# A change to a kernel

A Trainium2 kernel in Tile for eight cores. Each change is traced through the code before it is run; then its result is given, and at the end why.

## The inputs

From the reference program:

~~~python
D_MODEL = 1024
BATCH = 1
SEQ = 256
DEPTH = 2
GRID_W = 64
CTX_LEN = 256
N_MIXERS = 2
N_HEADS = 16
N_KV_HEADS = 4
HEAD_DIM = D_MODEL // N_HEADS
GROUP = N_HEADS // N_KV_HEADS
Q_DIM = N_HEADS * HEAD_DIM
KV_DIM = N_KV_HEADS * HEAD_DIM
WINDOW = 128
BLOCK = 128
ROPE_THETA = 10000.0
ROPE_QUARTER = HEAD_DIM // 4
CONV_WIDTH = 3
D_FF = 2816
N_MOD = 9
RMS_EPS = 1e-6
NEG_INF = -1e30
HALF_STEP = 0.5
kernel_name = 'hybrid_shortconv_swa_macaron_dit'
_drawn_inputs = setup_float32
def setup_float32(seed: int = 0) -> dict:
    key = jax.random.key(0)
    ks = jax.random.split(key, 16)
    n_conv = (DEPTH + 1) // N_MIXERS
    n_attn = DEPTH // N_MIXERS
    def w(k, shape, fan_in, gain=1.0):
        return gain * fan_in ** -0.5 * jax.random.normal(k, shape, jnp.float32)
    return {
        'x': jax.random.normal(ks[0], (BATCH, SEQ, D_MODEL), jnp.float32),
        'c': jax.random.normal(ks[1], (BATCH, D_MODEL), jnp.float32),
        'ctx': jax.random.normal(ks[2], (BATCH, CTX_LEN, D_MODEL), jnp.float32),
        'c_ctx': jax.random.normal(ks[3], (D_MODEL,), jnp.float32),
        'w_mod': w(ks[4], (DEPTH, D_MODEL, N_MOD * D_MODEL), D_MODEL, 0.5),
        'b_mod': 0.02 * jax.random.normal(ks[5], (DEPTH, N_MOD * D_MODEL), jnp.float32),
        'norm_g': 1.0 + 0.05 * jax.random.normal(ks[6], (DEPTH, 6, D_MODEL), jnp.float32),
        'ffn_w_gu': w(ks[7], (DEPTH, 2, D_MODEL, 2 * D_FF), D_MODEL),
        'ffn_w_down': w(ks[8], (DEPTH, 2, D_FF, D_MODEL), D_FF),
        'conv_w_in': w(ks[9], (n_conv, D_MODEL, 3 * D_MODEL), D_MODEL),
        'conv_w': w(ks[10], (n_conv, CONV_WIDTH, D_MODEL), CONV_WIDTH),
        'conv_w_out': w(ks[11], (n_conv, D_MODEL, D_MODEL), D_MODEL),
        'attn_w_qkv': w(ks[12], (n_attn, D_MODEL, Q_DIM + 2 * KV_DIM), D_MODEL),
        'attn_w_o': w(ks[13], (n_attn, Q_DIM, D_MODEL), Q_DIM),
        'attn_sink': 0.5 * jax.random.normal(ks[14], (n_attn, N_HEADS), jnp.float32),
    }
def setup_float32(seed=0):
    import zlib
    import numpy as np
    out = dict(_drawn_inputs(seed))
    spreads = {}
    factors = {'attn_sink': 8.0}
    for name, (base, spread) in spreads.items():
        noise = np.random.default_rng([zlib.crc32(name.encode()), seed]).standard_normal(out[name].shape)
        drawn = base * np.exp(spread * noise) if base else spread * noise
        out[name] = __import__('jax').numpy.asarray(drawn.astype(out[name].dtype))
    for name, factor in factors.items():
        out[name] = (out[name] * factor).astype(out[name].dtype)
    return out
def setup_inputs():
    return {k: jnp.asarray(v).astype(jnp.bfloat16) for k, v in setup_float32(0).items()}
~~~

## The kernel

This version passes the check below. Parts that the changes do not touch are left out, as marked.

~~~python
import heapq
import ml_dtypes
import numpy as np
from concourse import bass, mybir
bf = mybir.dt.bfloat16
f32 = mybir.dt.float32
AF = mybir.ActivationFunctionType
ALU = mybir.AluOpType
AX = mybir.AxisListType
ET = mybir.EngineType
D = 1024
KT = 8
T = 256
TS = 128
OT = 16
FF = 2816
FFC = 352
GROUPS = [list(range(8))]
FT = [(0, 128), (128, 128), (256, 96)]
NEG = -1e30
LAB = {}
QSCALE = 64**-0.5
NSEMS = 50
BONUS = (1.0, 0.7, 0.3, 0.0)
ROUNDS = 300
SEED = 0
AHEAD = 2.5
FILL0 = 5.0
STARTS = [(a, b) for a in (0.0, 4.0, 8.0, 12.0, 16.0) for b in (0.0, 10.0, 20.0, 30.0)]
def input_shard_spec():
    a = ("core_a", "core_b", "hbm")
    return {
        "c": (None, a),
        "c_ctx": (a,),
        "w_mod": (None, a, None),
        "ffn_w_down": (None, None, a, None),
        "conv_w": (None, None, a),
        "conv_w_out": (None, a, None),
        "attn_w_o": (None, a, None),
        "attn_sink": (None, a),
    }
def _tables():
    pos = np.arange(T)
    row, col = (pos // 64).astype(np.float32), (pos % 64).astype(np.float32)
    inv = (10000.0 ** (-np.arange(16, dtype=np.float32) / 16)).astype(np.float32)
    cos = np.zeros((128, T), np.float32)
    sin = np.zeros((128, T), np.float32)
    rot = np.zeros((128, 128), np.float32)
    for p in range(128):
        d = p % 64
        a, h, i = d // 32, (d % 32) // 16, d % 16
        ang = (row if a == 0 else col) * inv[i]
        cos[p], sin[p] = np.cos(ang), np.sin(ang)
        rot[p, p + 16 if h == 0 else p - 16] = -1.0 if h == 0 else 1.0
    q = np.arange(128)[:, None]
    j = np.arange(128)[None, :]
    m0 = np.where(j > q, NEG, 0.0)
    m1 = np.where(j < q, NEG, 0.0)
    b = ml_dtypes.bfloat16
    ca = np.stack([np.eye(128), np.ones((128, 128))], 1).astype(b)
    cb = np.stack([rot.T, m0, m1, m0.T, m1.T], 1).astype(b)
    return np.ascontiguousarray(ca), np.ascontiguousarray(cb), np.ascontiguousarray(np.stack([cos, sin], 1))
def region(ap):
    st = ap.ap
    ps, pn = st[0]
    sz = mybir.dt.size(ap.dtype)
    if str(ap.space) not in ("SB", "PSUM") and "SB" not in str(ap.space) and "PSUM" not in str(ap.space):
        return None
    p0, lo = divmod(ap.offset, ps)
    hi = lo + sum((n - 1) * s for s, n in st[1:]) + 1
    name = p0 // 128 or ap.tensor.name
    if "PSUM" in str(ap.space):
        lo, hi, sz = 0, 2048, 1
    return (name, p0 % 128, p0 % 128 + pn, lo * sz, hi * sz)
def free(ap):
    n = 1
    for _, c in ap.ap[1:]:
        n *= c
    return n
class Op:
    __slots__ = ("alts", "eng", "fn", "dur", "lat", "preds", "succs", "prio", "start", "end", "idx", "inst", "kind", "bonus", "bl", "vts", "extra", "ready", "grp", "ahead")
    def __init__(self, alts, lat, kind):
        self.alts, self.lat, self.kind = alts, lat, kind
        self.dur = min(d for _, _, d in alts)
        self.preds, self.succs, self.vts = set(), [], set()
        self.inst = None
class Recorder:
    def __init__(self):
        self.ops = []
        self.acc = {}
        self.bonus = None
        self.grp = None
        self.rings = {}
        self.vt = {}
    def add(self, alts, outs, ins, lat, kind="op", after=(), extra=0.0):
        op = Op(alts, lat, kind)
        op.idx, op.bonus, op.extra, op.grp = len(self.ops), self.bonus, extra, self.grp
        self.ops.append(op)
        LAB[op.idx] = (outs[0].tensor.name if outs else '?')
        op.preds.update(after)
        for aps, wr in ((ins, False), (outs, True)):
            for ap in aps:
                r = region(ap)
                if r is None:
                    continue
                if r[0] in self.vt:
                    op.vts.add(r[0])
                lst = self.acc.setdefault(r[0], [])
                keep = []
                for rr, w, o in lst:
                    hit = rr[1] < r[2] and r[1] < rr[2] and rr[3] < r[4] and r[3] < rr[4]
                    if hit and (wr or w) and o is not op:
                        op.preds.add(o)
                    inside = hit and rr[1] >= r[1] and rr[2] <= r[2] and rr[3] >= r[3] and rr[4] <= r[4]
                    if not (wr and inside and o is not op):
                        keep.append((rr, w, o))
                keep.append((r, wr, op))
                self.acc[r[0]] = keep
        return op
    def prepare(self):
        for o in self.ops:
            for p in o.preds:
                p.succs.append(o)
        for o in reversed(self.ops):
            o.bl = o.dur + max([o.lat + s.bl for s in o.succs], default=0.0)
            o.ahead = {}
            for s in o.succs:
                for w, d in s.ahead.items():
                    if d + o.dur + o.lat < AHEAD:
                        o.ahead[w] = max(o.ahead.get(w, 0.0), d + o.dur + o.lat)
                if s.kind == "wire":
                    o.ahead[s.idx] = max(o.ahead.get(s.idx, 0.0), o.dur + o.lat)
    def rank(self, lead, edge):
        for o in reversed(self.ops):
            if o.bonus is None:
                o.prio = 1e4 - o.extra if o.extra else o.dur + max([o.lat + s.prio for s in o.succs], default=0.0)
            else:
                o.prio = o.bl + lead * o.bonus + (edge if o.grp and o.grp[2] else 0.0)
    def backward(self):
        ops = self.ops
        nsucc = {o: len(o.succs) for o in ops}
        engines = sorted({o.eng for o in ops})
        pend = {e: [] for e in engines}
        avail = {e: [] for e in engines}
        freet = dict.fromkeys(engines, 0.0)
        rt = {}
        for o in ops:
            if nsucc[o] == 0:
                heapq.heappush(pend[o.eng], (0.0, -o.idx, o))
        left = len(ops)
        while left:
            t, e = min((freet[x] if avail[x] else max(freet[x], pend[x][0][0]), x) for x in engines if avail[x] or pend[x])
            while pend[e] and pend[e][0][0] <= t + 1e-9:
                o = heapq.heappop(pend[e])[2]
                heapq.heappush(avail[e], (-o.end, -o.idx, o))
            o = heapq.heappop(avail[e])[2]
            freet[e] = t + o.dur
            o.prio = 1e4 - o.extra if o.extra else t + o.dur
            left -= 1
            for p in o.preds:
                nsucc[p] -= 1
                rt[p] = max(rt.get(p, 0.0), t + o.dur + (0.0 if o.kind == "pe" and p.kind == "pe" else p.lat))
                if nsucc[p] == 0:
                    heapq.heappush(pend[p.eng], (rt[p], -p.idx, p))
    def schedule(self, est):
        ops = self.ops
        npred = {o: len(o.preds) for o in ops}
        ready_t = {}
        engines = sorted({e for o in ops for e, _, _ in o.alts})
        pend = {e: [] for e in engines}
        avail = {e: [] for e in engines}
        freet = dict.fromkeys(engines, 0.0)
        freet["DMA"] = 1.15
# ... lines 174 to 182 left out
        def push(o, t):
            for e, _, _ in o.alts:
                heapq.heappush(pend[e], (t, o.idx, o))
        def acquire(o, t):
            want = [v for v in o.vts if v not in assign]
            picks = []
            for v in want:
                key = self.vt[v]
                free = [(x[0], i) for i, x in enumerate(slots[key]) if x[1] and (key, i) not in picks]
                if not free:
                    return key
# ... lines 194 to 197 left out
                picks.append((key, max(fit)[1]))
            for v, (key, i) in zip(want, picks):
                slots[key][i][1] = False
                assign[v] = i
# ... lines 202 to 207 left out
        wires = {}
        while len(order) < len(ops):
            best = None
            for e in engines:
                while avail[e] and avail[e][0][1] in taken:
                    heapq.heappop(avail[e])
                while pend[e] and pend[e][0][1] in taken:
                    heapq.heappop(pend[e])
                if avail[e]:
# ... lines 217 to 219 left out
                else:
                    continue
                if best is None or t < best[0]:
                    best = (t, e)
            if best is None:
                return 1e9, None, None, None
            t, e = best
            while pend[e] and pend[e][0][0] <= t + 1e-9:
                _, i, o = heapq.heappop(pend[e])
                if i not in taken:
# ... lines 230 to 234 left out
            fn, dur = next((f, d) for x, f, d in o.alts if x == e)
            if len(o.alts) > 1 and (o.idx, e) not in deferred:
                deferred.add((o.idx, e))
                oe, of, od = next(a for a in o.alts if a[0] != e)
                if t < max(freet[oe], o.ready) + od < t + dur + (0.3 if e == "DVE" and not o.bonus else -0.02):
                    heapq.heappush(pend[e], (max(freet[oe], o.ready) + od, o.idx, o))
                    freet[e] = max(freet[e], t)
                    continue
            if o.kind == "load" and wires and not o.extra:
                hit = [wt for w, wt in wires.items() if t < wt < t + dur - 0.1 and ops[w].prio > o.prio]
                if hit:
                    heapq.heappush(pend[e], (min(hit) + 0.02, o.idx, o))
# ... lines 247 to 258 left out
            o.eng, o.fn, o.dur = e, fn, dur
            o.start, o.end = t, t + dur
            freet[e] = o.end
            order.append(o)
            wires.pop(o.idx, None)
            for w, d in o.ahead.items():
                wires[w] = max(wires.get(w, 0.0), t + d)
            for v in o.vts:
                users[v] -= 1
                vend[v] = max(vend.get(v, 0.0), o.end + o.lat)
                if users[v] == 0:
                    key = self.vt[v]
# ... lines 271 to 274 left out
            for s in o.succs:
                npred[s] -= 1
                ready_t[s] = max(ready_t.get(s, 0.0), o.end + (0.0 if o.kind == "pe" and s.kind == "pe" else o.lat))
                if npred[s] == 0:
                    s.ready = ready_t[s]
                    push(s, ready_t[s])
        order.sort(key=lambda o: (o.start, o.idx))
        return max(o.end for o in order), order, dict(assign), {o.idx: o.ready for o in ops if o.kind == "wire"}
class K:
    def __init__(self, tc, ins, outs):
        self.tc, self.nc, self.ins, self.out = tc, tc.nc, ins, outs[0]
        self.tiles, self.rings, self.assign = {}, {}, None
        self.nsem = 0
    def _dve(self, fn, outs, ins, n, fast=1):
        return self.R.add([("DVE", fn, 0.062 + n / 960.0 / fast)], outs, ins, 0.13)
    @staticmethod
    def _fast(aps, k):
        return k if all(a.dtype == bf and "PSUM" not in str(a.space) for a in aps) else 1
    def tt(self, out, a, b, op):
        v = self.nc.vector
        return self._dve(lambda: v.tensor_tensor(out=out, in0=a, in1=b, op=op), [out], [a, b], free(out), self._fast([out, a, b], 2))
    def ts(self, out, a, s1, op0, s2=None, op1=None):
        v = self.nc.vector
        kw = {} if op1 is None else dict(op1=op1)
        ex = [s for s in (s1, s2) if hasattr(s, "ap")]
        return self._dve(lambda: v.tensor_scalar(out=out, in0=a, scalar1=s1, scalar2=s2, op0=op0, **kw), [out], [a, *ex], free(out), self._fast([out, a], 4))
    def stt(self, out, a, s, b, op0, op1, accum=None):
        v = self.nc.vector
        ex = [s] if hasattr(s, "ap") else []
        kw = {} if accum is None else dict(accum_out=accum)
        return self._dve(
            lambda: v.scalar_tensor_tensor(out=out, in0=a, scalar=s, in1=b, op0=op0, op1=op1, **kw),
            [out] + ([] if accum is None else [accum]), [a, b, *ex], free(out) + (60 if ex else 0),
        )
    def cp(self, out, a, flex=False):
        v, sc = self.nc.vector, self.nc.scalar
        alts = [("DVE", lambda: v.tensor_copy(out, a), 0.062 + free(out) / 960.0 / self._fast([out, a], 4))]
        if flex:
            alts.append(("ACT", lambda: sc.activation(out, a, AF.Copy), 0.055 + free(out) / 1200.0))
        return self.R.add(alts, [out], [a], 0.14)
    def affine(self, out, a, s1, s2):
        v, sc = self.nc.vector, self.nc.scalar
        alts = [
            ("DVE", lambda: v.tensor_scalar(out=out, in0=a, scalar1=s1, scalar2=s2, op0=ALU.mult, op1=ALU.add), 0.2 + free(out) / 960.0 / self._fast([out, a], 4)),
            ("ACT", lambda: sc.activation(out, a, AF.Identity, scale=s1, bias=s2), 0.28 + free(out) / 1200.0),
        ]
        return self.R.add(alts, [out], [a, s1, s2], 0.14)
    def red(self, out, a, op, axis):
        v = self.nc.vector
        return self._dve(lambda: v.tensor_reduce(out=out, in_=a, axis=axis, op=op), [out], [a], free(a))
    def memset(self, out, val):
        v = self.nc.vector
        return self._dve(lambda: v.memset(out, val), [out], [], free(out))
    def act(self, out, a, func, scale=1.0, bias=0.0, accum=None):
        s = self.nc.scalar
        ex = [x for x in (scale, bias) if hasattr(x, "ap")]
        kw = {} if accum is None else dict(accum_out=accum)
        if func != AF.Copy:
            kw["bias"] = bias
        return self.R.add(
            [("ACT", lambda: s.activation(out, a, func, scale=scale, **kw), (0.055 if func in (AF.Copy, AF.Square) else 0.095) + free(out) / 1200.0 + 0.07 * len(ex) + (0.1 if accum is not None else 0))],
            [out] + ([] if accum is None else [accum]), [a, *ex], 0.15,
        )
    def mm(self, lst, after=None):
        t = self.nc.tensor
        def fn():
            for o, l, r, s, e in lst:
                i = t.matmul(o, l, r, start=s, stop=e)
            return i
        dur = sum(max(0.027, free(r) / 1950.0) for _, _, r, _, _ in lst)
        ins = [x for m in lst for x in (m[1], m[2])] + [m[0] for m in lst if not m[3]]
        return self.R.add([("PE", fn, dur)], [m[0] for m in lst], ins, 0.17, "pe", after=() if after is None else (after,))
    def tr(self, lst):
        t = self.nc.tensor
        def fn():
            for o, a, i in lst:
                r = t.transpose(o, a, i)
            return r
        dur = sum(max(0.03, free(o) / 1950.0) for o, _, _ in lst)
        return self.R.add([("PE", fn, dur)], [m[0] for m in lst], [x for m in lst for x in m[1:]], 0.17, "pe")
    def ld(self, out, in_, extra=0.0):
        if self.first:
            self.first += 1
            extra = self.first
        n = self.nc
        by = 1
        for _, c in out.ap:
            by *= c
        by *= mybir.dt.size(out.dtype)
        run = in_.ap[-1][1] * mybir.dt.size(out.dtype)
        dur = by / 332e3 * (2.0 if run < 512 else 1.0)
        dur = max(0.37, dur)
        return self.R.add([("DMA", lambda: n.sync.dma_start(out, in_), dur)], [out], [], 1.0, "load", extra=extra)
    def bcast(self, out, in_, extra=0.0, **kw):
        by = 1
        for _, c in in_.ap:
            by *= c
        by *= mybir.dt.size(in_.dtype) * (8 if "repeat" in kw else 1)
        def fn():
            sem = self.cc.sems[self.nsem]
            self.nsem += 1
            n = self.cc.remote_dma_broadcast_einops(out, in_, remote_sem=sem, **kw)
            self.cc.wait_inc(sem, n, acquire=[out])
        a = self.R.add([("POOL", fn, 0.05)], [out], [in_], 0.5, "send")
        return self.R.add([("DMA", None, by / 360e3)], [out], [in_], 0.3, "wire", after=[a], extra=extra)
    def T(self, pool, shape, dt, name):
        if name not in self.tiles:
            self.tiles[name] = pool.tile(shape, dt, name=name)
        return self.tiles[name]
    def ring(self, pool, key, shape, dt, n):
        if key not in self.rings:
            self.rings[key] = [pool.tile(shape, dt, name=f"{key}_{i}") for i in range(n)]
        self.nvt += 1
        name = self.nvt
        self.R.rings[key] = n
        self.R.vt[name] = key
        if self.assign is not None:
            return self.rings[key][self.assign.get(name, 0)]
        t = self.rings[key][0]
        return bass.AP(t.tensor, t.offset + 128 * self.nvt * t.ap[0][0], t.ap)
    def tmp(self, name, shape, dt, n=2):
        return self.ring(self.pa, name, shape, dt, n)
    def psum(self, tag):
        tag = {"dn": "dn"}.get(tag, "g")
        return self.ring(self.pp, tag, [128, 512], f32, 4)
    def run(self):
        tc, nc = self.tc, self.nc
        sb = tc.sbuf_pool
        with sb(name="w", bufs=1) as self.pw, sb(name="comm", bufs=1) as self.pc, sb(name="act", bufs=1) as self.pa, sb(
            name="st", bufs=1
        ) as self.ps, tc.psum_pool(name="psum", bufs=1) as self.pp:
            nc.scalar.preload_act_table_set("natural_log_exp_and_others")
            order = self.plan()
            with tc.collective(replica_groups=GROUPS, shared_outs=self.shared, sems=NSEMS) as self.cc:
                with tc.manual_schedule(engines={ET.PE, ET.DVE, ET.Activation, ET.SP}):
                    self.emit(order)
    def plan(self):
        self.R, self.nvt = Recorder(), 0
        self.record()
        R = self.R
        R.prepare()
        est, best = {}, None
        rng = np.random.RandomState(SEED)
        for i in range(ROUNDS):
            if i < len(STARTS) * 4 and i % 4 == 0:
                R.rank(*STARTS[i // 4])
                est = {}
            elif i:
                if est is None or (i % 10 == 0 and i > 20):
                    for o, (_, e, t0, t1, d) in zip([R.ops[x[0]] for x in best[1]], best[1]):
                        o.eng, o.start, o.end, o.dur = e, t0, t1, d
                    est = best[3]
                R.backward()
                if i > len(STARTS) * 4:
                    w = (0.5, 1.0, 2.0, 4.0)[i % 4]
                    shift = {}
                    for o in R.ops:
                        key = (o.bonus, int(o.start // 10))
                        if key not in shift:
                            shift[key] = rng.randn() * w
                        if not o.extra:
                            o.prio += shift[key] + rng.randn() * 0.2 * w
            end, order, assign, est = R.schedule(est)
            if best is None or end < best[0]:
                best = (end, [(o.idx, o.eng, o.start, o.end, o.dur) for o in order], assign, est)
        _, order, self.assign, _ = best
        vts = {o.idx: o.vts for o in R.ops}
        self.R, self.nvt = Recorder(), 0
        self.record()
        res = []
        for i, e, t0, t1, _ in order:
            o = self.R.ops[i]
            o.fn = next(f for x, f, _ in o.alts if x == e)
            o.start, o.end, o.eng = t0, t1, e
            o.vts, o.dur = vts[i], t1 - t0
            res.append(o)
        return self.fill(res)
    def fill(self, ops):
        held = {}
        for o in ops:
            for v in o.vts:
                a = held.setdefault(v, [o.start, o.end])
                a[0], a[1] = min(a[0], o.start), max(a[1], o.end + o.lat)
        busy = {}
        for v, (a, b) in held.items():
            busy.setdefault((self.R.vt[v], self.assign[v]), []).append((a, b))
        pe = sorted((o for o in ops if o.kind == "pe"), key=lambda o: o.start)
        t, extra = self.ident, []
        stop = max(o.start for o in pe if o.dur > 0.25 and (o.grp or (0, 0, 1))[2] == 0)
        rhs = self.tiles["ca"][:].rearrange("p a f -> p (a f)")
        for x, y in zip(pe, pe[1:]):
            a, b = x.end + 0.05, y.start - 0.25
            if b - a < 0.5 or y.start < FILL0 or x.start >= stop:
                continue
            for key, tiles in self.rings.items():
                if key not in ("g", "dn"):
                    continue
                free_ = [i for i in range(len(tiles)) if all(d < a or c > b + 0.4 for c, d in busy.get((key, i), []))]
                if free_:
                    bank = tiles[free_[0]][:, 0:256]
                    break
            else:
                continue
            n = 0
            while a + 0.14 < b and n < 0.75 * (b - x.end) / 0.14:
                o = Op([("PE", None, 0.13)], 0.17, "pe")
                o.fn = lambda bank=bank: self.nc.tensor.matmul(bank, t, rhs, start=True, stop=True)
                o.eng, o.start, o.end, o.idx, o.dur = "PE", a, a + 0.13, len(ops) + len(extra), 0.13
                extra.append(o)
                a += 0.14
                n += 1
        return sorted(ops + extra, key=lambda o: (o.start, o.idx))
    def emit(self, order):
        ends = []
        dep = mybir.DependencyInfo(mybir.DependencyClass.Sync, mybir.DependencyReason.DATA)
        wires = [o.end for o in order if o.kind == "wire"]
        for o in order:
            self.__dict__.setdefault('OL',[]).append(o)
            if o.fn is None:
                continue
            o.inst = o.fn()
            if o.kind == "load":
                near = any(o.start - 1.0 < w <= o.start + 0.01 for w in wires)
                t = o.start - (1.1 if near else 1.9)
                gate = None
                for e, g in reversed(ends):
                    if e <= t:
                        gate = g
                        break
                if gate is not None and t > 1.0:
                    self.tc.add_manual_dep(o.inst.ins, gate.ins.name, dep, reason="pace loads")
            elif o.kind in ("op", "pe"):
                ends.append((o.end, o.inst))
                ends.sort(key=lambda x: x[0])
    def record(self):
        tc, nc, ins = self.tc, self.nc, self.ins
        if self.assign is None:
            self.pid = nc.sync.partition_id()
            self.pk = nc.sync.snap(self.pid // 2)
            self.tabs = [nc.inline_tensor(t, name=f"tab{i}") for i, t in enumerate(_tables())]
        pid, pk = self.pid, self.pk
        ca_d, cb_d, tr_d = self.tabs
        pw, pc, pa, ps = self.pw, self.pc, self.pa, self.ps
        w = self.w = {}
        for n in (0, 2, 3, 5):
            w["dn", n] = self.T(pw, [128, 3, D], bf, f"dn{n}")
        gu = self.T(pw, [128, 3, KT * 2 * FFC], bf, "gu023")
        for i, n in enumerate((0, 2, 3)):
            w["gu", n] = gu[:, i].rearrange("p (k a f) -> p k a f", k=KT, a=2)
        w["gu", 5] = self.T(pw, [128, KT, 2, FFC], bf, "gu5")
        w["ci"] = self.T(pw, [128, KT, 3, 128], bf, "ci")
        w["co"] = self.T(pw, [128, D], bf, "co")
        w["q"] = self.T(pw, [128, KT, 128], bf, "wq")
        w["k"] = self.T(pw, [128, KT, 2, 64], bf, "wk")
        w["v"] = self.T(pw, [128, KT, 64], bf, "wv")
        w["o"] = self.T(pw, [128, D], bf, "wo")
        ca = self.T(pw, [128, 2, 128], bf, "ca")
        cb = self.T(pw, [128, 5, 128], bf, "cb")
        trg = self.T(pw, [128, 2, T], f32, "trg")
        self.ident, self.ones, self.cb, self.trg = ca[:, 0, :], ca[:, 1, :], cb, trg
        self.wmt = [self.T(pw, [128, 3 * D], bf, f"wm{i}") for i in range(2)]
        c_in = self.T(ps, [128, 2], bf, "c_in")
        brow = self.T(ps, [72, 2, 128], bf, "brow")
        grow = self.T(ps, [48, 2, 128], bf, "grow")
        own_in = [self.T(ps, [2 * OT, D], bf, f"own_in{s}") for s in range(2)]
        xin = self.T(ps, [128, D], bf, "xin")
        cwr = self.T(ps, [3, 128], bf, "cwr")
        self.sink = self.T(ps, [128, 2], bf, "sink")
        self.eps = self.T(ps, [128, 1], f32, "eps")
        gall = self.gall = self.T(pc, [128, 2, 4, KT * TS], bf, "gall")
        self.snd, self.rcv, self.hown = {}, {}, {}
        for u in range(4):
            self.snd[u] = self.T(pc, [128, 8, KT, OT], bf, f"snd{u}")
            for b in range(2):
                self.rcv[u, b] = self.T(pc, [128, 8, KT, OT], bf, f"rcv{u}{b}")
                self.hown[u, b] = self.T(pc, [128, KT, OT], bf, f"hown{u}{b}")
        self.msnd = [self.T(pc, [128, 24, 2], f32, f"ms{i}") for i in range(2)]
        self.mrcv = [self.T(pc, [128, 8, 24, 2], f32, f"mr{i}") for i in range(3)]
        flat = gu[0:16].rearrange("p a f -> p (a f)")
        self.frcv = [flat[:, 8192 * h : 8192 * h + 8192].rearrange("p (r f) -> p r f", r=8) for h in range(2)]
        self.shared = [t[:] for t in [*self.rcv.values(), gall, *self.mrcv, gu]]
        self.cnt = [0] * 4
        self.gv = {}
        self.params = {}
        kr = lambda ap: ap.rearrange("(k p) m -> p k m", p=128)
        ld = self.ld
        self.first = 1
        ld(c_in[:, 0:1], ins["c"][0].unsqueeze(1))
        ld(c_in[:, 1:2], ins["c_ctx"][:].unsqueeze(1))
        nm = ("x", "ctx")
        def ldo(u):
            s, t = u // 2, u % 2
            ld(own_in[s][OT * t : OT * t + OT, :], ins[nm[s]][0, bass.ds(pid * OT + TS * t, OT), :])
        def load_mod(n):
            t = self.wmt[n % 2]
            lo, hi = (0, 2) if n == 0 else (3 * n - 1, min(3 * n + 2, 18))
            for a in range(lo, hi):
                if True:
                    b = a + 1
                    src = ins["w_mod"][a // 9, :, (a % 9) * D : (a % 9) * D + (b - a) * D]
                    ld(t[:, (a - lo) * D : (b - lo) * D], src)
        load_mod(0)
        ld(brow[:], ins["b_mod"].rearrange("l (t p) -> t l p", p=128))
        ld(ca[:], ca_d[:])
        ld(xin[:], ins["x"][0, 0:TS])
        ldo(0)
        ldo(1)
        def load_ffn(n):
            l, j = n // 3, (n % 3) // 2
            for half in range(2):
                for k in range(2):
                    src = kr(ins["ffn_w_gu"][l, j, :, bass.ds(pid * FFC + half * FF, FFC)])
                    ld(w["gu", n][:, 4 * k : 4 * k + 4, half, :], src[:, 4 * k : 4 * k + 4, :])
            src = ins["ffn_w_down"][l, j]
            for f in range(2):
                ld(w["dn", n][:, f, :], src[128 * f : 128 * f + 128])
            ld(w["dn", n][0:96, 2, :], src[256:352])
        ld(grow[:], ins["norm_g"].rearrange("l j (k p) -> (j k) l p", p=128))
        load_ffn(0)
        self.first = 0
        ldo(2)
        ldo(3)
        load_mod(1)
        ld(cwr[:], ins["conv_w"][0])
        for t in range(3):
            for k in range(2):
                ld(w["ci"][:, 4 * k : 4 * k + 4, t, :], kr(ins["conv_w_in"][0, :, bass.ds(pid * 128 + t * D, 128)])[:, 4 * k : 4 * k + 4])
        ld(w["co"][:], ins["conv_w_out"][0])
        self.memset(self.eps[:], 1e-6)
        e1, e2 = self.T(ps, [128, 2], f32, "e1"), self.T(ps, [128, 2], f32, "e2")
        self.cs = self.T(ps, [128, 2], bf, "cs")
        self.act(e1[:], c_in[:], AF.Exp, scale=-1.0)
        self.ts(e1[:], e1[:], 1e18, ALU.min)
        self.act(e2[:], e1[:], AF.Ln, bias=1.0)
        self.act(e1[:], e2[:], AF.Exp, scale=-1.0)
        self.tt(self.cs[:], c_in[:], e1[:], ALU.mult)
        self.bT = self.T(ps, [128, 18, KT], f32, "bT")
        self.gT = self.T(ps, [128, 2, 6, KT], f32, "gT")
        self.cw = self.T(ps, [128, 3], f32, "cw")
        pb = lambda tag: self.psum(tag)[:].bitcast(bf)
        pt = pb("sm")
        self.tr([(pt[:, 72 * l : 72 * l + 72], brow[:, l, :], self.ident[0:72, 0:72]) for l in range(2)])
        self.cp(self.bT[:].rearrange("p j k -> p (j k)"), pt[:, 0:144])
        self.mod_piece(0)
        pt = pb("sm")
        self.tr([(pt[:, 48 * l : 48 * l + 48], grow[:, l, :], self.ident[0:48, 0:48]) for l in range(2)])
        self.cp(self.gT[:].rearrange("p l j k -> p (l j k)"), pt[:, 0:96])
        self.R.bonus = BONUS[0]
        ss, rs = self.T(ps, [128, 1], f32, "ss"), self.T(ps, [128, 1], f32, "rs")
        sq = self.tmp("sq", [128, D], bf, 1)
        self.act(sq[:], xin[:], AF.Square, accum=ss[:])
        self.act(rs[:], ss[:], AF.Ln, scale=1.0 / D, bias=self.eps[:])
        self.act(rs[:], rs[:], AF.Exp, scale=-0.5)
        dg = self.T(self.ps, [128, 128], bf, "dg")
        self.ts(dg[:], self.ident, rs[:], ALU.mult)
        h0 = gall[:, 1, 0].rearrange("p (k t) -> p k t", k=KT)
        for q in range(2):
            pt = self.psum("dn")[:].rearrange("p (k t) -> p k t", t=TS)
            self.mm([(pt[:, k, :], xin[:, 128 * (4 * q + k) : 128 * (4 * q + k) + 128], dg[:], True, True) for k in range(4)])
            self.cp(h0[:, 4 * q : 4 * q + 4, :], pt, flex=True)
        self.xo, self.s0 = {}, {}
        rhs = {0: lambda k: h0[:, k, :]}
        pts = {}
        for s in range(2):
            self.R.bonus = BONUS[2 * s + 1 - s]
            pt = pts[s] = pb("gu")
            self.tr([(pt[:, 32 * k : 32 * k + 32], own_in[s][:, 128 * k : 128 * k + 128], self.ident[0:32, 0:32]) for k in range(KT)])
            for t in (1, 0):
                u = 2 * s + t
                self.xo[u] = self.T(ps, [128, KT, OT], f32, f"xo{u}")
                self.cp(self.xo[u][:], pt[:, 0:256].rearrange("p (k t) -> p k t", k=KT)[:, :, OT * t : OT * t + OT], flex=True)
        self.R.bonus = None
        self.mod_params(0)
        self.R.bonus = BONUS[0]
        A, B = self.params["A", 0], self.params["B", 0]
        for k in range(KT):
            self.affine(h0[:, k, :], h0[:, k, :], A[:, k, 0:1], B[:, k, 0:1])
        for u in (1, 2, 3, 0):
            self.R.bonus = BONUS[u]
            self.sumsq(u)
            if u:
                rhs[u] = self.norm0(u)
        self.R.bonus = None
        pt = pb("sm")
        self.tr([(pt[:, 0:3], cwr[:], self.ident[0:3, 0:3])])
        self.cp(self.cw[:], pt[:, 0:3])
        for n in range(6):
            if n == 1:
                load_ffn(2)
            if n == 2:
                load_ffn(3)
            if n == 3:
                qkv = ins["attn_w_qkv"][0]
                ld(w["q"][:], kr(qkv[:, bass.ds(pid * 128, 128)]))
                ld(w["k"][:, :, 0, :], kr(qkv[:, bass.ds(pk * 64 + 1024, 64)]))
                self.cp(w["k"][:, :, 1, :], w["k"][:, :, 0, :])
                ld(w["v"][:], kr(qkv[:, bass.ds(pk * 64 + 1280, 64)]))
                ld(w["o"][:], ins["attn_w_o"][0])
                ld(trg[:], tr_d[:])
                ld(cb[:], cb_d[:])
                ld(self.sink[:], ins["attn_sink"][0].unsqueeze(0).to_broadcast([128, 2]))
                load_ffn(5)
            self.mod_piece(n + 1)
            self.mod_params(n + 1)
            if n < 5:
                load_mod(n + 2) if n + 2 <= 6 else None
            for u in range(4 if n < 4 else 2):
                self.R.bonus, self.R.grp = BONUS[u], (n, u, 0)
                if n == 1:
                    if u % 2 == 0:
                        self.conv(u // 2, rhs)
                        self.R.grp = (n, u, 0)
                    self.R.bonus, self.R.grp = BONUS[u], (n, u, 0)
                    self.down([(self.cact[u // 2][:, TS * (u % 2) : TS * (u % 2) + TS], 128)], lambda f, m, k: w["co"][:, 128 * k : 128 * k + 128], u)
                elif n == 4:
                    if u == 0:
                        self.attn(rhs)
                    self.down([(self.aact[:, TS * u : TS * u + TS], 128)], lambda f, m, k: w["o"][:, 128 * k : 128 * k + 128], u)
                else:
                    self.ffn(u, n, rhs[u])
                if n == 5:
                    self.final(u)
                else:
                    rhs[u] = self.boundary(u, n)
            self.R.bonus = self.R.grp = None
    def mod_piece(self, n):
        w = self.wmt[n % 2]
        nt = 16 if n == 0 else 8 if n == 6 else 24
        g0 = 0 if n == 0 else 3 * n - 1
        pm = self.psum("sm")
        self.mm([(pm[:, 2 * t : 2 * t + 2], w[:, 128 * t : 128 * t + 128], self.cs[:], True, True) for t in range(nt)])
        b = self.bT[:, g0 : g0 + nt // KT, :].rearrange("p j k -> p (j k)").unsqueeze(2).to_broadcast([128, nt, 2])
        ms, mr = self.msnd[n % 2], self.mrcv[n % 3]
        self.stt(ms[:, 0:nt, :], b, 0.125, pm[:, 0 : 2 * nt].rearrange("p (a b) -> p a b", b=2), ALU.mult, ALU.add)
        self.bcast(mr[:, :, 0:nt, :], ms[:, 0:nt, :], extra=0.0 if n else 1.0, repeat="R p a b -> S p R a b")
    def mod_params(self, n):
        nt = 16 if n == 0 else 8 if n == 6 else 24
        mr = self.mrcv[n % 3]
        m = self.T(self.ps, [128, nt // KT, KT, 2], f32, f"mod{n}")
        self.red(m[:].rearrange("p a k s -> p (a k) s"), mr[:, :, 0:nt, :].rearrange("p r t s -> p t s r"), ALU.add, AX.X)
        gt = lambda n, j: self.gT[:, n // 3, 2 * (n % 3) + j, :].unsqueeze(2).to_broadcast([128, KT, 2])
        if n < 6:
            A = self.T(self.ps, [128, KT, 2], f32, f"A{n}")
            o = 0 if n == 0 else 1
            self.stt(A[:], m[:, o + 1], 1.0, gt(n, 0), ALU.add, ALU.mult)
            self.params["A", n], self.params["B", n] = A, m[:, o]
        if n > 0:
            G = self.T(self.ps, [128, KT, 2], f32, f"G{n - 1}")
            self.stt(G[:], m[:, 0], 1.0 if (n - 1) % 3 == 1 else 0.5, gt(n - 1, 1), ALU.mult, ALU.mult)
            self.params["G", n - 1] = G
    def sumsq(self, u):
        sq = self.tmp("sqx", [128, KT, OT], bf)
        self.act(sq[:], self.xo[u][:], AF.Square)
        p = self.psum("sm")
        self.mm([(p[:, 0:OT], self.ones, sq[:, k, :], k == 0, k == KT - 1) for k in range(KT)])
        self.s0[u] = self.T(self.ps, [128, OT], f32, f"s0{u}")
        self.cp(self.s0[u][:], p[:, 0:OT])
    def swiglu(self, pg, pu, m, n, name):
        e = self.tmp("e", [128, T], bf)[0:m, 0:n]
        ln = self.tmp("ln", [128, T], f32)[0:m, 0:n]
        sg = self.tmp("sg", [128, T], bf)[0:m, 0:n]
        gu = self.tmp("gu_", [128, T], bf)[0:m, 0:n]
        a = self.tmp(name, [128, n], bf, 3)
        self.act(e, pg, AF.Exp, scale=-1.0)
        self.ts(e, e, 1e18, ALU.min)
        self.cp(gu, pg, flex=True)
        self.tt(gu, pu, gu, ALU.mult)
        self.act(ln, e, AF.Ln, bias=1.0)
        self.act(sg, ln, AF.Exp, scale=-1.0)
        self.tt(a[0:m], gu, sg, ALU.mult)
        return a
    def ffn(self, u, n, rhs):
        wg, wd = self.w["gu", n], self.w["dn", n]
        pg, pu, pm = (self.psum("gu") for _ in range(3))
# ... lines 749 to 760 left out
    def down(self, acts, wt, u):
        p = [self.psum("dn")[:].rearrange("p (a t) -> p a t", a=4) for _ in range(2)]
        last = len(acts) - 1
        for f, (a, n) in enumerate(acts):
            for q in range(2):
                self.mm([(p[q][:, m, :], wt(f, n, 4 * q + m), a[0:n], f == 0 and m == 0, f == last and m == 3) for m in range(4)])
        b = self.cnt[u] % 2
        snd = self.snd[u]
        for q in range(2):
            dst = snd[:, :, 4 * q : 4 * q + 4, :].rearrange("p r m t -> p m r t")
            self.cp(dst, p[q].rearrange("p m (r t) -> p m r t", t=OT), flex=True)
        self.bcast(self.rcv[u, b][:], snd[:], rearrange="R p S k t -> S p R k t")
    def combine(self, u, n):
        self.R.grp = (n, u, 1)
        s = u // 2
        G = self.params["G", n]
# ... lines 777 to 780 left out
        x = self.xo[u]
        if s == 0 or n == 3:
            y = self.psum("sm")[:, 0 : KT * OT]
            self.mm([(y, self.ident, r[:, i].rearrange("p k t -> p (k t)"), i == 0, i == 7) for i in range(8)])
            y = y.rearrange("p (k t) -> p k t", t=OT)
        else:
# ... lines 787 to 810 left out
    def boundary(self, u, n):
# ... lines 812 to 814 left out
        A, B = self.params["A", n + 1], self.params["B", n + 1]
# ... lines 816 to 841 left out
    def norm0(self, u):
# ... lines 843 to 853 left out
        g = self.gall[:, 1, u].rearrange("p (r k t) -> p r k t", r=8, t=OT)
        self.bcast(g, h[:], extra=1.0 if u == 1 else 0.0, repeat="R p k t -> S p R k t")
        return lambda k: g[:, :, k, :]
    def final(self, u):
# ... lines 858 to 863 left out
        for i in range(2):
            fs = slice(512 * i, 512 * i + 512)
            p = self.psum("gu")[:].bitcast(bf)[0:OT, 0:512]
            self.tr([(p[:, 128 * k : 128 * k + 128], xb[:, 4 * i + k, :], self.ident) for k in range(4)])
            self.cp(fsnd[:, fs], p, flex=True)
        self.bcast(self.frcv[u], fsnd[:], repeat="R p f -> S p R f")
        self.store(self.out[0, TS * u : TS * u + TS].rearrange("(r p) f -> p r f", p=OT), self.frcv[u])
    def store(self, out, a):
        self.R.add([("DMA", lambda: self.nc.sync.dma_start(out=out, in_=a), 0.8)], [], [a], 0.0, "store")
# ... lines 873 to 901 left out
    def attn(self, rhs):
# ... lines 903 to 957 left out
        for kk in range(2):
            for h in range(2):
# ... lines 960 to 962 left out
                for t in range(2):
                    q = qh[h][:, 128 * t : 128 * t + 128]
                    o = 128 * (1 - t)
                    if kk == 0:
                        lst.append((p[:, t, :], q, qr[:], True, False))
                        lst.append((p[:, t, o : o + 128], self.ident, (m0, m1)[t], False, True))
                    else:
                        lst.append((p[:, t, :], q, kz[:], True, True))
# ... lines 971 to 979 left out
        pT, ps = {}, {}
        for kk in range(2):
            for h in range(2):
# ... lines 983 to 985 left out
                for c in range(2):
                    src = (qr, kz)[kk][:, 128 * c : 128 * c + 128]
                    lst.append((p[:, c, :], src, qh[h][:], c == 0, False))
                    for t in range(2):
                        if kk == 0 and c != t:
                            lst.append((p[:, c, 128 * t : 128 * t + 128], self.ident, (m0t, m1t)[t], False, False))
                self.mm(lst)
        for kk in range(2):
            for h in range(2):
                hp = slice(64 * h, 64 * h + 64)
                p = ps[h, kk]
                self.mm([
                    (p[:, c, 128 * t : 128 * t + 128], nm[:, 2 * h + t : 2 * h + t + 1].to_broadcast([128, 128]), self.ident, False, c == 1 and t == 1)
                    for c in range(2) for t in range(2)
                ])
# ... lines 1001 to 1004 left out
        for h in range(2):
            hp, hd = slice(64 * h, 64 * h + 64), slice(64 - 64 * h, 128 - 64 * h)
            for kk in range(2):
                lst = [(ph[h][:, 0:T], vt[:, h, 2 * kk + c, :], pT[h, kk][:, c, :], kk == 0 and c == 0, False) for c in range(2)]
                if kk == 1:
                    lst += [(ph[h][:, 128 * t : 128 * t + 128], esw[:, h, t, :], self.ident, False, t == 1) for t in range(2)]
                self.mm(lst)
            self.act(rd[hp], ph[h][hd, 0:T], AF.Ln)
# ... lines 1013 to 1015 left out
def kernel(tc, ins, outs):
    k = K(tc, ins, outs); k.run()
    for o in k.OL:
        print('OPL', o.idx, o.eng, o.kind, round(o.start, 3), round(o.end, 3), getattr(getattr(o.inst, 'ins', None), 'name', None), LAB.get(o.idx, 'fill'), round(o.lat,2), ','.join(str(p.idx) for p in o.preds) or '-')
~~~

## The check

Each version is built for the chip and then run in the instruction-level simulator with its race detector on. The run must end, and the outputs must be finite and agree with the reference within bounds. A version can fail by a data race, a semaphore race, a deadlock, NaN or inf, wrong values, a read of memory that it has not written, or a refusal by the build. The simulator fills memory that was never written with NaN and refuses most reads of bytes that still belong to an earlier tile. Tile gives a tile its slot at its first write; tiles of one tag take their slots in the order in which the code first writes them, while other ready work may be reordered; a deadlock over slots is found when the kernel is built. The race detector takes semaphore waits and drains, with what follows from them, as order. Queue order serves between TensorE's matmuls and transposes, except in the row-tile case below; on another engine it does not order a compute instruction's write after an earlier compute instruction's read, whatever the distance. It also counts as data races, when nothing orders them, two engines on one PSUM bank and 32-partition quadrant, reads included; two matmuls from different row tiles of one tiling mode into one bank and quadrant; and two Pool instructions in which different Q7 cores both read or both write the same 16 partitions, the cores being counted from each operand's start partition. A wait on an engine's compute instruction covers its earlier compute instructions. Most reads of SBUF or PSUM bytes last written under another tensor's name are refused, padding included.

## Change 1, to the kernel above

~~~diff
--- before.py
+++ after.py
@@ -25,7 +25,7 @@
 ROUNDS = 300
 SEED = 0
 AHEAD = 2.5
-FILL0 = 5.0
+COLD = 9.0
 STARTS = [(a, b) for a in (0.0, 4.0, 8.0, 12.0, 16.0) for b in (0.0, 10.0, 20.0, 30.0)]
 def input_shard_spec():
     a = ("core_a", "core_b", "hbm")
@@ -459,12 +459,15 @@
         for v, (a, b) in held.items():
             busy.setdefault((self.R.vt[v], self.assign[v]), []).append((a, b))
         pe = sorted((o for o in ops if o.kind == "pe"), key=lambda o: o.start)
-        t, extra = self.ident, []
+        wz, extra = self.tiles["wz"], []
+        t, rhs = wz[:, 0:128], wz[:]
         stop = max(o.start for o in pe if o.dur > 0.25 and (o.grp or (0, 0, 1))[2] == 0)
-        rhs = self.tiles["ca"][:].rearrange("p a f -> p (a f)")
-        for x, y in zip(pe, pe[1:]):
-            a, b = x.end + 0.05, y.start - 0.25
-            if b - a < 0.5 or y.start < FILL0 or x.start >= stop:
+        first = Op([("PE", None, 0.1)], 0.17, "pe")
+        first.start, first.end = 0.4, 0.5
+        for x, y in zip([first] + pe, pe):
+            step = 0.22 if y.start < COLD else 0.14
+            a, b = x.end + 0.05, y.start - (0.1 if y.start < COLD else 0.25)
+            if b - a < (0.25 if y.start < COLD else 0.5) or x.start >= stop:
                 continue
             for key, tiles in self.rings.items():
                 if key not in ("g", "dn"):
@@ -476,12 +479,12 @@
             else:
                 continue
             n = 0
-            while a + 0.14 < b and n < 0.75 * (b - x.end) / 0.14:
+            while a + step < b and n < (0.95 if y.start < COLD else 0.75) * (b - x.end) / step:
                 o = Op([("PE", None, 0.13)], 0.17, "pe")
                 o.fn = lambda bank=bank: self.nc.tensor.matmul(bank, t, rhs, start=True, stop=True)
                 o.eng, o.start, o.end, o.idx, o.dur = "PE", a, a + 0.13, len(ops) + len(extra), 0.13
                 extra.append(o)
-                a += 0.14
+                a += step
                 n += 1
         return sorted(ops + extra, key=lambda o: (o.start, o.idx))
     def emit(self, order):
@@ -600,6 +603,8 @@
             for k in range(2):
                 ld(w["ci"][:, 4 * k : 4 * k + 4, t, :], kr(ins["conv_w_in"][0, :, bass.ds(pid * 128 + t * D, 128)])[:, 4 * k : 4 * k + 4])
         ld(w["co"][:], ins["conv_w_out"][0])
+        wz = self.T(ps, [128, T], bf, "wz")
+        self.memset(wz[:], 1.0)
         self.memset(self.eps[:], 1e-6)
         e1, e2 = self.T(ps, [128, 2], f32, "e1"), self.T(ps, [128, 2], f32, "e2")
         self.cs = self.T(ps, [128, 2], bf, "cs")
~~~

### Trace

**Step 1. The diff in order.**
- Hunk 1: `FILL0` goes, `COLD = 9.0` comes.
- Hunk 2, `fill`: the operands of the filler matmuls change from `ident`/`ca` to the SBUF tile `wz`. A dummy `first` (0.4 to 0.5) is put ahead of the PE list. Below 9.0 the step is 0.22, the tail margin 0.1 and the minimum gap 0.25, and the lower start bound is gone. PSUM rings `g` and `dn` are touched.
- Hunk 3: the loop count uses `step` and 0.95.
- Hunk 4, `record`: `wz`, [128, 256] bf16 in pool `ps`, and a recorded memset of 1.0 in front of the `eps` memset.

**Step 2. Names.** Is `FILL0` used anywhere else in print? Its only use was the removed condition. `self.tiles["wz"]` is filled by `self.T`, and `plan` calls `record` before `fill`, so the key exists. `first` appears only as `x`: it needs `.start` and `.end`, both are set, and it never enters `extra`. No Python fault.

**Step 3. Operand legality.** The stationary operand is `wz[:, 0:128]`, bf16, 128 partitions by 128 columns. The moving operand is `wz[:]`, 256 columns. The output is `bank = tiles[i][:, 0:256]`, f32, 1024 bytes, inside one 2 KiB bank. The Trainium skill's page on TensorE allows 512 moving columns and fp32 into PSUM. The product is 128.0 everywhere, finite. `wz` costs 512 bytes per partition; part of the pools is hidden, so no total can be formed, and the growth is small.

**Step 4. PSUM banks in the early gaps.** Could a filler write into a bank that holds live data? A bank is chosen only if every holding has `d < a or c > b + 0.4`, where `d` includes the latency. Fillers start between `a` and `b`, and `emit` follows start order, so each lies wholly before or wholly after any user in trace order. The ring tile is the same object that the users get, so the dependencies on it are tracked. For the gap from `first`, `a = 0.55`; no bank has been held yet, and the earliest PE user starts at or after `y.start`.

Do written bits leak? A filler has `start=True` and leaves bits set on columns 0 to 255. The next group, for example `down`, starts with `f == 0 and m == 0`. By the Trainium skill's PSUM page that clears the whole bank on the quadrants written, so columns from m = 1 on overwrite. A transposed bank is overwritten as well. This holds.

**Step 5. Load gates.** Fillers are of kind "pe" and enter `ends`, so a load may now be gated on a filler. `add_manual_dep` takes `gate` from instructions already emitted, so every edge points back in emission order. A filler waits for nothing emitted later. No cycle follows from the gates.

**Step 6. Who writes `wz` before the first read?** Fillers are appended after scheduling and are not recorded in `Recorder`. The scheduler therefore never learns that a PE instruction reads `wz`. The order between the memset and the first filler comes only from the sort key `(o.start, o.idx)`.

First trip: `x = first`, `y = pe[0]`. The transposes and `mod_piece` need loads. The DMA is free from 1.15, a load lasts at least 0.37 and its latency is 1.0, so `y.start` is above 2.5. That gives `a = 0.55`, `step = 0.22`, and fillers at 0.55, 0.77, 0.99 and so on; a middle one lies near 1.65, the last one below `y.start - 0.32`. With `y.start` at 4.0, for example, `b = 3.9` and the count cap is 0.95 * 3.4 / 0.22 = 14.7, so 15 fillers. The memset must therefore have a start of at most 0.55.

**Step 7. When does the memset start?** Its duration is 0.062 + 256/960 = 0.329. It has no predecessor and so is ready at 0. With only the printed memsets, `eps` lasts 0.063 and `wz` runs from 0.063 to 0.392 or from 0 to 0.329. Either way it precedes 0.55, and the filler would be traced behind it and wait for it.

What of its priority? In `rank`, `bonus` is None and there is no successor, so `prio = o.dur + 0 = 0.329`. In `backward` it is a sink available from time 0, and it goes into an early DVE gap of the backward pass, so `t + dur` is small again. Any other DVE operation that is ready at 0 and feeds real work has a larger priority and goes ahead of it. Position in the recording does not help, since the priority leads.

**Step 8. Are there other DVE operations ready at 0?** The bodies of `attn` and `conv` are partly left out, so their setup cannot be read. The printed attention matmuls constrain it, though. `lst.append((p[:, t, :], q, qr[:], True, False))` uses `q = qh[h][:, 128 * t : ...]` over all 128 partitions. `w["k"][:, :, 1, :]` is a copy of `w["k"][:, :, 0, :]`, so the keys stand in both halves. A per-head score then needs the other 64 partitions of `qh[h]` to be zero. The value matmul gives the denominator in `ph[h][hd, 0:T]`, which needs a constant half in `vt`.

If the zeros of `qh` come from `self.memset`, which is DVE only, two memsets of 256 columns cost 0.329 each. They have no predecessors, and their priorities carry the whole tail of the kernel behind attention, tens of units against 0.329. The DVE order would be `eps` 0 to 0.063, `qh` 0.063 to 0.721, and `wz` at 0.721 at the earliest, later still if `vt` is set the same way. DVE has nothing from loads before about 2.5, so nothing else disturbs this order.

The filler at 0.55 would then be emitted before the memset. Trace order makes it a read of `wz` with no earlier writer; tracking would only make the memset wait for the read. The old operand `ca` was guarded by `y.start < FILL0`; that guard is gone and the new writer has no edge in its place.

**Step 9. Correction of scope.** Step 7 by itself closes safely, so the failure rests on the inferred memsets of step 8, not on a printed one. The inference is fairly strong: 0.487 of ready DVE work besides `eps` suffices to push `wz` past 0.55. A hidden mask multiplication in place of a memset might leave it safe.

**Step 10. Weighing.** Banks, bits, gates and operand rules hold. The risky access is the first filler's read of `wz` at 0.55. No recorded edge closes it, only a planned start of an operation with the lowest priority. The forecast is a read of memory never written, met at the first filler. A pass remains if DVE has little other work ready at 0, and it would rest on `first.end = 0.5` lying after 0.392.

Verdict before the run: it reads memory that it has not written, or goes out of bounds (chance of passing: 39 in 100).

### Result

The version read memory that it had not written, or went out of bounds.

~~~text
concourse.bass_interp.WorkerFailure: Worker process crashed during simulation: 1 (exit code 1), 2 (exit code 1), 3 (exit code 1), 5 (exit code 1), 6 (exit code 1), 7 (exit code 1), 8 (exit code 1)
Worker 1 raised RuntimeError: Attempt to read data for sbuf tensor wz_164 (id: 58) accessed memory that's uninitialized
(The other workers' errors are in this exception's `raised`, and on stderr.)
~~~

## Trying a fix

Step 8 found it: the `sbuf tensor wz_164` of the message is `wz`, read by the unrecorded filler at 0.55 before its memset is emitted. The delaying DVE work is likely hidden memsets. The repair must fix emission order, so `emit` writes `wz` before its loop.

~~~diff
--- before.py
+++ after.py
@@ -490,4 +490,5 @@
     def emit(self, order):
         ends = []
+        self.nc.vector.memset(self.tiles["wz"][:], 1.0)
         dep = mybir.DependencyInfo(mybir.DependencyClass.Sync, mybir.DependencyReason.DATA)
         wires = [o.end for o in order if o.kind == "wire"]
@@ -605,5 +606,4 @@
         ld(w["co"][:], ins["conv_w_out"][0])
         wz = self.T(ps, [128, T], bf, "wz")
-        self.memset(wz[:], 1.0)
         self.memset(self.eps[:], 1e-6)
         e1, e2 = self.T(ps, [128, 2], f32, "e1"), self.T(ps, [128, 2], f32, "e2")
~~~

The memset of all 256 columns is now traced before every filler, whatever the plan says, so each filler waits for it. `record` still creates the tile, and the recorded operations are again those of the passing kernel. No space is added. The remaining risk is a second fault of the early fillers, in a PSUM bank or a load gate, which the first one hid. Steps 4 and 5 argue against it. Chance of passing: 91 in 100.

The patched version passed the check.

The run confirms that emitting the `wz` memset ahead of the loop removes the unwritten read; the patched version was not run on a chip. It cures the fault: Tile sees the writer first, whatever the plan. It gives up the planner's account of 0.329 on DVE and no part of the change. That hidden memsets delayed the old one is a guess at left-out lines, which the run does not test.

## Why change 1 failed

The deciding rule comes from the check: a read needs an earlier write, and Tile takes earlier from the order in which instructions are emitted. A planned start is no edge. Before the change the fillers read `ca`, loaded among the first and also read by recorded transposes, and `y.start < FILL0` kept them out of gaps that ended before 5.0. On a chip (not run) the filler would multiply stale bytes into a free bank. On the printed groups the next `start=True` clears that bank's bits over the quadrants it writes, as the Trainium skill's PSUM page states, and overwrites, so likely only the checker objects.

The trace in hindsight. Steps 6 to 8 decided it: no recorded edge from the memset to the fillers, the first filler at 0.55, and a low priority for a sink. Recounted: 0.063 + 0.658 = 0.721 holds with the rounded durations (0.720 without rounding), and 0.55 - 0.063 = 0.487 and 15 fillers for `y.start` 4.0 hold. Step 7 leaves out the random shift that `plan` adds to priorities after `backward`. Step 10 puts the margin loosely: emission goes by planned start, so a pass needs the memset to start by 0.55, as step 6 says, and its end at 0.392 against `first.end` does not matter. Step 8 rested on left-out lines of `attn`: the `qh` and `vt` memsets are inferred, and the printed memsets alone would have left `wz` ready by 0.392. The result settles the open doubt of step 9, since the memset was emitted after a filler, and the patched version passed once the memset stood ahead of the loop. Which operations pushed it back stays unshown.

To carry over. When instructions are inserted after a list scheduler has run, check that the writer of each operand they read is emitted ahead of them, because the planner has an edge for it or because the code places it first; a priority alone does not ensure that. A writer whose only readers are the inserted ones looks like a sink to the planner and can drift late.
